# A change to a kernel

A Trainium2 kernel in raw Bass. Each change is traced through the code before it is run; then its result is given, and at the end why.

## The inputs

From the reference program:

~~~python
D_MODEL = 1024
BATCH = 1
SEQ = 512
DEPTH = 2
N_MIXERS = 2
SSM_GROUP = 16
SSM_GROUPS = D_MODEL // SSM_GROUP
SSM_STATE = 64
CONV_WIDTH = 3
FFN_HIDDEN = ((8 * D_MODEL + 3 * 256 - 1) // (3 * 256)) * 256
N_SSM_LAYERS = (DEPTH + 1) // 2
N_CONV_LAYERS = DEPTH // 2
RMS_EPS = 1e-6
DT_MIN = 1e-3
DT_MAX = 1e-1
N_ATTN_LAYERS = (DEPTH + 1) // 2
N_HGRN_LAYERS = DEPTH // 2
ATTN_HEAD_DIM = 64
ATTN_HEADS = D_MODEL // ATTN_HEAD_DIM
DILATED_PATTERNS = ((128, 1), (512, 4), (2048, 16))
N_GROUPS = len(DILATED_PATTERNS)
ROPE_THETA = 10000.0
HGRN_EXPAND = 128
HGRN_HEADS = D_MODEL // HGRN_EXPAND
HGRN_DK = HGRN_EXPAND
HGRN_DV = D_MODEL // HGRN_HEADS
HGRN_CHUNK = 64
D_FF = 4 * D_MODEL
LN_EPS = 1e-5
DEEPNORM_ALPHA = (2 * DEPTH) ** 0.25
DEEPNORM_BETA = (8 * DEPTH) ** -0.25
F32 = jnp.float32
_drawn_inputs = setup_inputs
def setup_inputs(seed=0):
    out = dict(first_inputs(seed))
    for name, value in second_inputs(seed + 1).items():
        if name != "x":
            out[name + "_2"] = value
    return out
def setup_inputs(seed=0):
    import zlib
    import numpy as np
    out = dict(_drawn_inputs(seed))
    spreads = {}
    factors = {'norm1_g': 4.498,
     'norm2_g': 6.319,
     'b_ada': 2.91,
     'ssm_a_re': 64.0,
     'ssm_a_im': 47.384,
     'ssm_log_step': 55.64,
     'ssm_b_re': 64.0,
     'ssm_b_im': 64.0,
     'ssm_c_re': 64.0,
     'ssm_c_im': 64.0,
     'final_g': 2.819,
     'hgrn_norm_g_2': 24.077,
     'lb_logits_2': 8.0}
    for name, (base, spread) in spreads.items():
        noise = np.random.default_rng([zlib.crc32(name.encode()), seed]).standard_normal(out[name].shape)
        drawn = base * np.exp(spread * noise) if base else spread * noise
        out[name] = __import__('jax').numpy.asarray(drawn.astype(out[name].dtype))
    for name, factor in factors.items():
        out[name] = (out[name] * factor).astype(out[name].dtype)
    return out
~~~

## The kernel

This version passes the check below. Parts that the changes do not touch are left out, as marked.

~~~python
import itertools
import math
from contextlib import ExitStack
import numpy as np
from concourse import mybir
from concourse.alu_op_type import AluOpType as ALU
F32 = mybir.dt.float32
F32R = mybir.dt.float32r
BF16 = mybir.dt.bfloat16
I32 = mybir.dt.int32
ACT = mybir.ActivationFunctionType
AX = mybir.AxisListType
P = 128
D = 1024
T = 512
KT = D // P
HALF = 4 * 512
FFN0 = 2816
FFN1 = 4096
DFF_CHUNKS0 = (8, 8, 6)
CL = 8
NC_S5 = T // CL
ALPHA = 4 ** 0.25
RMS_EPS, LN_EPS = 1e-6, 1e-5
N_ADA = 24
N_ADA_PE = 8
ADA2 = [8, 12, 13, 9, 14, 15, 10, 11, 16, 17, 18, 19] + list(range(20, 2 * N_ADA))
ADA2_END = (3, 7, 10, 12)
NEG = -1.0e30
KEY0 = (0, 0, 32, 64)
P_SSM = 0
P_FFN_A = P_SSM + 4
P_CONV = P_FFN_A + 17
P_CONVO = P_CONV + 8
P_FFN_B = P_CONVO + 2
P_ATTN = P_FFN_B + 17
P_ATTNO = P_ATTN + 24
P_FFN_C = P_ATTNO + 2
P_HGRN = P_FFN_C + 16
P_HGRNO = P_HGRN + 10
P_FFN_D = P_HGRNO + 2
N_PAIRS = P_FFN_D + 16
def hgrn_parts(un):
    p = P_HGRN
    if un == 0:
        return (p, 512, 0), (p, 512, 256), (p + 1, 256, 0)
    if un == 3:
        return (p + 8, 256, 0), (p + 9, 512, 0), (p + 9, 512, 256)
    return (p + 3 * un, 256, 0), (p + 3 * un + 1, 256, 0), (p + 3 * un - 1, 256, 0)
HB = ((6, 0), (6, 0), (6, 4), (6, 4))
HO = ((6, 2), (6, 2), (6, 4), (6, 4))
HG_Q_ACC = (2, 0, 0, 0)
H2 = T // 2
LAST = {1: P_FFN_A - 1, 2: P_CONV - 1, 3: P_FFN_B - 1, 4: P_ATTN - 1, 5: P_FFN_C - 1, 6: P_HGRN - 1, 7: P_FFN_D - 1, 8: N_PAIRS - 1}
LN_INDEX = {5: 0, 6: 1, 7: 2, 8: 3}
def half(h):
    return slice(h * H2, (h + 1) * H2)
def first_halved(n):
    return 6 if n == 1 else 4
def tiles_done(n, k, h):
    f = first_halved(n)
    before = 0 if n == 1 else 10 + 12 * (n - 2)
    return before + (k + 1 if k < f else f + h * (KT - f) + k - f + 1)
def squares_done(n, k, h):
    return 8 + tiles_done(n, k, h)
def square_adds_done(n, k, h):
    f = first_halved(n)
    before = 0 if n == 1 else 7 + 9 * (n - 2)
    return before + (k if k < f else f - 1 + h * (7 - f) + k - f + 1)
def halves_done(n, h):
    return 2 * (n - 1) + h + 1
def normed_done(n, k, h):
    return 16 * (n - 1) + 8 * h + k + 1
def norm_bank(n, h):
    return 4 * ((LAST[n] + 1 + h) % 2)
def half_width(p):
    if P_CONV <= p < P_CONVO:
        return (4 * 384, 4 * 384)
    if P_ATTN <= p < P_ATTNO:
        return (4 * 384, 4 * 384)
    if P_HGRN <= p < P_HGRNO:
        return (2048, 2048) if p in (P_HGRN, P_HGRNO - 1) else (1024, 1024)
    if p in (P_FFN_A + 15, P_FFN_A + 16, P_FFN_B + 15, P_FFN_B + 16):
        return (2048, 1024)
    return (2048, 2048)
def build(nc, xT, xU, cT, cC, adap, adaw, bada, norms, s5a, s5bc, s5d, wstream, convw, lnp, hgn, lbl,
          rot, masks, hmask, consts, jsel, gsel, out):
    with ExitStack() as ctx:
        masks = masks.bitcast(BF16)
        def sem(name):
            return ctx.enter_context(nc.semaphore(name))
# ... lines 92 to 115 stand in the diff
        Ft = sb("Ft", [P, 2, 2, 4, 8, 16], c=s5)
        etmp = sb("etmp", [P, 2, 8, 4, 16], c=s5)
        ftmp = sb("ftmp", [P, 2, 4, 8, 16], c=s5)
# ... lines 119 to 124 stand in the diff
        prmi = sb("prmi", [P, 32], I32, c=s5)
        XU = sb("XU", [P, 64, NC_S5], c=s5)
        BC = sb("BC", [P, 4, 32, 16], c=s5)
        RHO = sb("RHO", [P, 32, NC_S5], c=s5)
        CS = sb("CS", [P, 2, 32, NC_S5], c=s5)
        bada_s = sb("bada_s", [P, 48], c=s5)
        cs = sb("cs", [P, KT], c=s5)
        csb = sb("csb", [P, KT, 32], c=s5)
        arow = sb("arow", [P, T], c=s5)
        PH = sb("PH", [P, 7, 32], c=s5)
        SH = sb("SH", [P, 7, 32], c=s5)
        ct = sb("ct", [P, 2 * T], c=s5)
        GS = sb("GS", [P, P + 8], c=s5)
        ABg = sb("ABg", [P, 8, 16], c=s5)
        JS = sb("JS", [1, 8, P], c=s5)
        prm = sb("prm", [P, 24, 32], c=s5)
        AP_ = sb("AP_", [P, 2, 9, 32], c=s5)
        QP = sb("QP", [P, 2, 8, 32], c=s5)
        AB_f = sb("AB_f", [P, 2, KT], c=s5)
        FT = sb("FT", [P, 2, 4, P], c=s5)
        Kf = sb("Kf", [P, 8, 64], c=s5)
        u_s = sb("u_s", [P, 2, T], c=s5)
        U_s = sb("U_s", [P, 2, 8, NC_S5], c=s5)
        rt = sb("rt", [P, 2, 4 * NC_S5], c=s5)
        Xin = sb("Xin", [P, 2, 4, NC_S5 + 1], c=s5)
        Yi = sb("Yi", [P, 8, 4, 16], c=s5)
# ... lines 151 to 156 stand in the diff
        Wl = sb("Wl", [P, 2, 2 * HALF], F32R, c=ws)
        ws.close()
        WhA, WlA, QKb = [], [], []
        for w, name in ((WhA, "WhA"), (WlA, "WlA")):
            for s in range(2):
                w.append(sb(name + str(s), [P, 8 * 384], F32R))
                QKb.append(sb(name + "_QK" + str(s), [P, 2, T]))
        tmp = sb("tmp", [P, 4, T])
        nv = sb("nv", [P, 3, T])
        mu = sb("mu", [P, T])
        SQA = nv[:, 1, :]
        at = ExitStack()
        ROT = tmp[:, 2:4, :]
        MK = sb("MK", [P, 4, 512], BF16, c=at)
        QK = sb("QK", [P, 6, T], c=at)
        V0 = sb("V0", [P, 6, P], c=at)
        V12 = sb("V12", [P, 4, 2 * P], c=at)
        QKT = ([QKb[x // 2][:, x % 2, :] for x in range(6)], [QK[:, x, :] for x in range(6)])
        swp = (mu, Rn)
        Pr = (nv[:, 0, :], nv[:, 1, :])
        PT = (nv[:, 2, :], sq[:, 0, :])
        V0T = sq[:, 1, :]
        sm = sb("sm", [P, 2, 4], c=at)
        at.close()
        hg = ExitStack()
        HM = sb("HM", [P, 4, P], c=hg)
        RST = sb("RST", [P, T], c=hg)
        HQ, HKD, HKE, HS0, HS1 = (sb(n, [P, T], c=hg) for n in ("HQ", "HKD", "HKE", "HS0", "HS1"))
        Hq = (HQ, sq[:, 1, :])
        Hkd = (HKD, tmp[:, 1, :])
        Hke = (HKE, tmp[:, 2, :])
        Hf = (HS1, nv[:, 0, :])
        Hb = (HS0, tmp[:, 0, :])
        Heb = (tmp[:, 3, :], nv[:, 2, :])
        Hemb = (mu, nv[:, 1, :])
        HkT = (HS0, mu)
        Ham = (HS1, tmp[:, 0, :])
        Hv = (nv[:, 0, :], nv[:, 2, :])
        Hln = (nv[:, 1, :], HS0)
        Hr = (Rn, HS1)
        Hon = tmp[:, 3, :]
        HV = sb("HV", [P, 4, 256], c=hg)
        SS = sb("SS", [P, 7, P], c=hg)
        hg.close()
        cv = ExitStack()
        CVb = sb("CVb", [P, 2 + T], c=cv)
        adab = sb("adab", [P, 2, HALF], c=cv)
# ... lines 204 to 209 stand in the diff
        ada_pe, rho_done = sem("ada_pe"), sem("rho_done")
        x_in = sem("x_in")
        xu_in = sem("xu_in")
        late_in = sem("late_in")
        raw_in = [sem("raw_in0"), sem("raw_in1")]
        ada2_in = [sem("ada2_in0"), sem("ada2_in1")]
        ada2_used, c2_in, c2_act = sem("ada2_used"), sem("c2_in"), sem("c2_act")
        split_h = sem("split_h")
        split_l = sem("split_l")
        acc_ready = sem("acc_ready")
        free_act = sem("free_act")
        free_dve = sem("free_dve")
        out_done = sem("out_done")
        v_ord = sem("v_ord")
        a_ord = sem("a_ord")
        nm_x = sem("nm_x")
        nm_sq = sem("nm_sq")
        nm_sa = sem("nm_sa")
        nm_mm = sem("nm_mm")
        nm_xs = sem("nm_xs")
        nm_mean = sem("nm_mean")
        nm_v = sem("nm_v")
        nm_r0 = sem("nm_r0")
        nm_t = sem("nm_t")
        nm_h = sem("nm_h")
        nm_l = sem("nm_l")
        nm_xb = sem("nm_xb")
        acc_half = sem("acc_half")
        class Order:
            def __init__(self, eng, s):
                self.eng, self.s, self.n = eng, s, 0
            def step(self, ins):
                ins.then_inc(self.s, 1)
                self.n += 1
            def sync(self):
                self.eng.wait_ge(self.s, self.n)
            def link(self, ins):
                self.step(ins)
                self.sync()
        s5_s = {n: sem("s5_" + n) for n in (
            "fir", "mods", "cact", "ab", "sel", "rn", "ru", "abu", "tab", "e", "f", "tr", "ftc", "kx", "kf", "inc",
            "xin", "inter", "yi", "y", "gh", "gl", "xr", "us", "xu", "u", "f1", "row", "col", "rnp", "bb", "nc", "prm_a", "prm_v")}
        lb_diff, lb_done = sem("lb_diff"), sem("lb_done")
        hid_t = sem("hid_t")
        hid_f = sem("hid_f")
        hid_h = sem("hid_h")
        hid_l = sem("hid_l")
        at_s = {n: sem("at_" + n) for n in (
            "swap",
            "qf",
            "swf",
            "qk",
            "v0t",
            "v0x",
            "v0",
            "v",
            "s",
            "max",
            "p",
            "pn",
            "pt",
            "ptc",
            "o",
            "otl")}
        def by_block(a, f):
            return a[:, 256 * f:256 * f + 256].rearrange("p (b r n) -> p r b n", b=4, r=2)
        def by_class2(a, f):
            return a[:, 256 * f:256 * f + 256].rearrange("p (r b n) -> p r b n", r=2, b=4)
        def w_part(w, wa, p, h, n):
            if P_ATTN <= p < P_ATTNO:
                return wa[p % 2][:, h * n:(h + 1) * n]
            return w[:, p % 2, h * HALF:h * HALF + n]
        def w_high(p, h, n):
            return w_part(Wh, WhA, p, h, n)
        def w_low(p, h, n):
            return w_part(Wl, WlA, p, h, n)
        def attn_bank(un, i):
            return (11 * un + i) % 4
        hg_s = {n: sem("hg_" + n) for n in (
            "sf",
# ... lines 290 to 307 left out
            "sq",
# ... lines 309 to 330 left out
        def _(sp):
# ... lines 332 to 334 left out
            sp.dma_start(cst[:, 0:3 * P], consts[:, :]).then_inc(cst_in, 16)
# ... lines 336 to 338 left out
            for i in range(4):
                sp.dma_start(ada_land[i][:, :], adap[2 + i]).then_inc(land_in[i], 16)
            for dst, src in ((BM[:, :, :], hmask[:, 4 * P + T:].rearrange("p (x n) -> p x n", x=2)), (NRM[:, :, :], norms), (bada_s[:, :], bada[:, 0:48]),
# ... lines 342 to 347 left out
            for dst, src in ((LNP[:, :, :], lnp), (CW[:, :, :], convw), (HG[:, :], hgn), (LB[:, 0:2, :], lbl)):
                sp.dma_start(dst, src).then_inc(late_in, 16)
            def load(p, widths):
                for h in range(2):
# ... lines 352 to 355 left out
                    sp.dma_start(raw[:, h, 0:widths[h]], wstream[p][:, h * HALF:h * HALF + widths[h]]).then_inc(raw_in[h], 16)
# ... lines 357 to 390 left out
        def _(pe):
            mm = nc.tensor.matmul
            def norm_sums(n, h):
# ... lines 394 to 396 left out
                mm(PS[:, b, c], ones_d, SQA[:, c], start=True, stop=False)
                if ln is not None:
                    pe.wait_ge(nm_xs, 2 * ln + h + 1)
                    mm(PS[:, b + 1, c], ones_d, nv[:, 0, c], start=True, stop=False)
                    mm(PS[:, b + 1, c], ones_d, X[:, KT - 1, c], start=False, stop=True).then_inc(nm_mean, 1)
                pe.wait_ge(nm_sq, squares_done(n, 7, h))
                mm(PS[:, b, c], ones_d, sq[:, 1, c], start=False, stop=True).then_inc(nm_mm, 1)
            pe.wait_ge(cst_in, 16)
            for k in range(KT):
                pe.wait_ge(nm_sq, k + 1)
                mm(PS[:, 7, :], ones_d, sq[:, k % 2, :], start=k == 0, stop=k == KT - 1).then_inc(nm_mm, 1)
            pe.wait_ge(s5_s["cact"], 1)
            for k in range(N_ADA_PE):
                if 2 <= k < 6:
                    pe.wait_ge(land_in[k - 2], 16)
                    w = ada_land[k - 2][:, :]
# ... lines 413 to 419 left out
            for j in range(4):
                last = mm(PS[:, 4, 4 * j:4 * j + 4], arow[:, j * P:(j + 1) * P], ident.rearrange("p (a x) -> p a x", a=4)[:, :, 0], start=True, stop=True)
# ... lines 422 to 424 left out
            rr = Rn[0:1, :].rearrange("p (c j) -> p j c", j=CL)
# ... lines 426 to 428 left out
            def s5_transposes(t, c):
# ... lines 430 to 432 left out
                for i in range(4):
                    last = nc.tensor.transpose(PS[:, 1, i * P:(i + 1) * P], Ft[:, t % 2, c, i, :, :].rearrange("p j h -> p (j h)"), ident)
# ... lines 435 to 471 left out
            for t in range(KT):
# ... lines 473 to 501 left out
                for j in range(CL):
                    for e in range(2):
                        r = slice(64 * e, 64 * e + 64)
                        last = mm(yp[r, :, j], Yi[r, j, :, :].rearrange("p g h -> p (g h)"), ident[r, 64 * e:64 * e + 64],
# ... lines 506 to 512 left out
            def product(p, s, kt, nt, xh, xl, by_k=False, ready=None, lead=4):
                wait_pair(p)
                w = nt * P
                def one(k, m):
                    if ready is not None and m == 0:
                        ready(k)
                    c0 = (k // 4) * HALF + (k % 4) * w + m * P
# ... lines 520 to 536 left out
            def first_product(p, nt, n, lead):
                wait_pair(p)
                s, w = p % 2, nt * P
                def one(k, m, c):
                    c0 = (k // 4) * HALF + (k % 4) * w + m * P
# ... lines 542 to 593 left out
            def last_product(p, n, kt):
                wait_pair(p)
                s = p % 2
                for h in range(2):
                    c = half(h)
                    for i, m in enumerate((0, 2, 1, 3) if n == 1 else range(4)):
                        o = half_tile(p, h, i)
                        for k in range(kt):
                            c0 = (k // 4) * HALF + (k % 4) * 512 + m * P
# ... lines 603 to 676 left out
            def attn_value_blocks(un):
                pe.wait_ge(at_s["v0t"], 2 * un + 2)
                for i, firsts in ((9, (0, 64)), (10, (32,))):
                    attn_free(un, i)
                    for w, n0 in enumerate(firsts):
                        for hf in range(2):
                            j = 2 * w + hf
                            c0 = 256 * hf + 2 * n0
                            last = nc.tensor.transpose(PS[:, attn_bank(un, i), j * P:(j + 1) * P], V0T[:, c0:c0 + P], ident)
# ... lines 686 to 706 left out
            def transposes(un, r):
                for h in range(2):
                    pe.wait_ge(at_s["pn"], 8 * un + 2 * r + h + 1)
                    for j in range(4):
                        last = nc.tensor.transpose(PS[:, 4 + h, j * P:(j + 1) * P], Pr[h][:, j * P:(j + 1) * P], ident)
# ... lines 712 to 757 left out
            def out_part(m, k):
                c0 = (k // 4) * HALF + (k % 4) * 512 + m * P
# ... lines 760 to 782 left out
            def hg_tile(part, m, bank, ks, inc=0):
                p, w, c = part
                s = p % 2
                for k in ks:
                    c0 = (k // 4) * HALF + (k % 4) * w + c + m * P
# ... lines 788 to 793 left out
            def hg_values(part, r, bank, inc=0):
# ... lines 795 to 798 left out
                for k in range(KT):
                    c0 = (k // 4) * HALF + (k % 4) * w + c
# ... lines 801 to 805 left out
            def hg_transposes(un):
                pe.wait_ge(hg_s["v"], un + 1)
                for h in range(2):
                    pe.wait_ge(hg_s["ke"], 2 * un + h + 1)
                    for r in range(4):
                        last = nc.tensor.transpose(PS[:, HB[un][h] + 1, r * P:(r + 1) * P], Hke[h][:, r * P:(r + 1) * P], ident)
# ... lines 812 to 842 left out
            def hg_mean(un, h):
                pe.wait_ge(hg_s["sq"], 2 * un + h + 1)
                mm(PS[:, HO[un][h] + 1, :], ones_h, sq[:, h, :], start=True, stop=True).then_inc(hg_s["ms"], 1)
# ... lines 846 to 901 left out
            def hg_out_part(m, k):
                c0 = (k // 4) * HALF + (k % 4) * 512 + m * P
# ... lines 904 to 930 left out
        def _(act):
            o = Order(act, a_ord)
            A = nc.scalar.activation
            def squares(n, ks, h=None):
                c = slice(0, T) if h is None else half(h)
                for k in ks:
# ... lines 937 to 944 left out
                    A(SQA if n and k == 0 else sq[:, k % 2, c], X[:, k, c], ACT.Square).then_inc(nm_sq, 1)
            def rsqrt_estimate(n, h):
# ... lines 947 to 949 left out
                A(Rn[:, c], nv[:, 1, c], ACT.Exp, scale=-0.5).then_inc(nm_r0, 1)
# ... lines 951 to 1020 left out
            nc.scalar.copy(PS[:, 2, :], Rn[:, :]).then_inc(s5_s["rnp"], 1)
# ... lines 1022 to 1086 left out
            def shift1(k):
                return MODS[:, 24 + k:25 + k]
# ... lines 1089 to 1136 left out
            norm(2, lambda k: MODS[:, 48 + k:49 + k])
            act.wait_ge(lb_diff, 1)
            o.link(A(LB[:, 3, :], LB[:, 2, :], ACT.Sigmoid, scale=-1.0))
            A(LB[:, 2, :], LB[:, 2, :], ACT.Sigmoid).then_inc(lb_done, 1)
# ... lines 1141 to 1154 left out
            norm(3, lambda k: MODS[:, 72 + k:73 + k])
# ... lines 1156 to 1225 left out
            norm(5, lambda k: LNP[:, 1, k:k + 1])
# ... lines 1227 to 1235 left out
            norm(6, lambda k: LNP[:, 3, k:k + 1])
# ... lines 1237 to 1274 left out
            def hg_core(un, p2, p3):
# ... lines 1276 to 1281 left out
                for h in range(2):
                    g = 2 * un + h
                    act.wait_ge(hg_s["o"], g + 1)
                    A(sq[:, h, :], PS[:, HO[un][h], :], ACT.Square).then_inc(hg_s["sq"], 1)
# ... lines 1286 to 1310 left out
            norm(7, lambda k: LNP[:, 5, k:k + 1])
            sq_relu(P_FFN_D)
            norm(8, lambda k: LNP[:, 7, k:k + 1])
        @block.vector
        def _(dve):
# ... lines 1316 to 1440 left out
            STT(Rn[:, :], yv[:, :], 1.5, PS[:, 5, :], ALU.add, ALU.mult).then_inc(s5_s["rn"], 1)
# ... lines 1442 to 1504 left out
            link(TT(MODS[:, 0:16].rearrange("p (a j) -> p j a", a=4), PS[:, 4, 0:16].rearrange("p (j a) -> p j a", j=4),
                    bada_s[:, 0:16].rearrange("p (a j) -> p j a", a=4), ALU.add))
            step(V_.tensor_copy(AB_f[:, 1, :], MODS[:, 0:8]))
            link(STT(AB_f[:, 0, :], MODS[:, 8:16], 1.0, NRM[:, 0, :], ALU.add, ALU.mult))
# ... lines 1509 to 1540 left out
            def ada2(a):
                dve.wait_ge(ada2_in[a % 2], 16 * (a // 2 + 1))
                for m in range(2):
                    w = adab[:, a % 2, m * D:(m + 1) * D]
                    x = 2 * ADA2[a] + m
                    ins = STT(w, w, 1.0, c_act2[:, :], ALU.mult, ALU.mult, accum_out=MODS[:, x:x + 1])
# ... lines 1547 to 1550 left out
            def add_square(n, k, h=0):
# ... lines 1552 to 1556 left out
                TT(SQA[:, c], SQA[:, c], sq[:, k % 2, c], ALU.add).then_inc(nm_sa, 1)
            for j in range(4):
# ... lines 1559 to 1566 left out
                link(TT(MODS[:, 16 + 2 * j:18 + 2 * j], MODS[:, 16 + 2 * j:18 + 2 * j], bada2[:, 2 * j:2 * j + 2], ALU.add))
                if j == 3:
                    link(TT(MODS[:, 24:40], MODS[:, 24:40], bada2[:, 8:24], ALU.add))
                    link(STT(AM[:, 1, :], MODS[:, 32:40], 1.0, NRM[:, 1, :], ALU.add, ALU.mult))
# ... lines 1571 to 1578 left out
                for m in range(2):
# ... lines 1580 to 1582 left out
                    STT(tmp[:, 2 + m, :], v, MODS[:, 16 + t:17 + t], tmp[:, m, :], ALU.mult, ALU.mult).then_inc(hid_f, 1)
# ... lines 1584 to 1586 left out
            def gated_tile(m, h):
                p, t, c = P_SSM + 3, 6 + m, half(h)
                dve.wait_ge(hid_t, 6 + 2 * h + m + 1)
                STT(tmp[:, 2 + m, c], half_tile(p, h, 2 * m), MODS[:, 16 + t:17 + t], tmp[:, m, c], ALU.mult, ALU.mult).then_inc(hid_f, 1)
                dve.wait_ge(hid_f, 6 + 2 * h + m + 1)
                TT(X[:, t, c], X[:, t, c], tmp[:, 2 + m, c], ALU.add).then_inc(nm_x, 1)
            NORM = {
                1: (lambda k: AM[:, 1, k:k + 1], lambda k: MODS[:, 24 + k:25 + k], RMS_EPS),
                2: (lambda k: AM[:, 2, k:k + 1], lambda k: MODS[:, 48 + k:49 + k], RMS_EPS),
                3: (lambda k: AM[:, 3, k:k + 1], lambda k: MODS[:, 72 + k:73 + k], RMS_EPS),
                4: (lambda k: NRM[:, 4, k:k + 1], None, RMS_EPS),
                5: (lambda k: LNP[:, 0, k:k + 1], lambda k: LNP[:, 1, k:k + 1], LN_EPS),
                6: (lambda k: LNP[:, 2, k:k + 1], lambda k: LNP[:, 3, k:k + 1], LN_EPS),
                7: (lambda k: LNP[:, 4, k:k + 1], lambda k: LNP[:, 5, k:k + 1], LN_EPS),
                8: (lambda k: LNP[:, 6, k:k + 1], lambda k: LNP[:, 7, k:k + 1], LN_EPS)}
            AHEAD = 3
            def rstd(n, h):
# ... lines 1604 to 1617 left out
                newton(Rn[:, c], nv[:, 2, c], nv[:, 0, c], nv[:, 1, c])
            def scaled(n, k, h):
# ... lines 1620 to 1622 left out
                if n in LN_INDEX:
# ... lines 1624 to 1627 left out
                    STT(t, t, gain(k), Rn[:, c], ALU.mult, ALU.mult).then_inc(nm_t, 1)
                elif bias is None:
                    STT(X[:, k, c], X[:, k, c], gain(k), Rn[:, c], ALU.mult, ALU.mult).then_inc(nm_t, 1)
                else:
                    STT(t, X[:, k, c], gain(k), Rn[:, c], ALU.mult, ALU.mult).then_inc(nm_t, 1)
# ... lines 1633 to 1748 left out
            def gated(g2):
                return lambda k, ps, c: STT(X[:, k, c], ps, MODS[:, g2 + k:g2 + k + 1], X[:, k, c], ALU.mult, ALU.add)
            def swiglu(p0, g2, n):
                p = p0
                for tiles in DFF_CHUNKS0:
                    for j in range(tiles // 2):
# ... lines 1755 to 1758 left out
                        if p == P_FFN_A + 1:
                            dve.wait_ge(ada2_used, 16)
                            link(TT(MODS[:, 40:48], MODS[:, 40:48], bada2[:, 24:32], ALU.add))
                        p += 1
                    for d in range(2):
                        if tiles == DFF_CHUNKS0[2] and d == 1:
                            if n == 2:
                                dve.wait_ge(ada2_used, len(ADA2))
                                link(TT(MODS[:, 48:96], MODS[:, 48:96], bada2[:, 32:80], ALU.add))
                                for i, c0 in ((2, 56), (3, 80)):
                                    link(STT(AM[:, i, :], MODS[:, c0:c0 + 8], 1.0, NRM[:, i, :], ALU.add, ALU.mult))
# ... lines 1770 to 1777 left out
            def gated2(g2):
                def add(k, ps, c):
                    for m in range(2):
                        STT(X[:, k + m, c], ps[:, m, :], MODS[:, g2 + k + m:g2 + k + m + 1], X[:, k + m, c], ALU.mult, ALU.add).then_inc(nm_x, 1)
# ... lines 1782 to 1821 left out
            TT(LB[:, 2, :], LB[:, 1, :], LB[:, 0, :], ALU.subtract).then_inc(lb_diff, 1)
            link(V_.memset(CVb[:, 0:2], 0.0))
            for j in range(8):
# ... lines 1825 to 1831 left out
                link(TS(tmp[:, 3, :], CVb[:, 2:], CW[:, 2, j:j + 1], None, ALU.mult))
                link(STT(tmp[:, 3, :], CVb[:, 1:T + 1], CW[:, 1, j:j + 1], tmp[:, 3, :], ALU.mult, ALU.add))
                link(STT(tmp[:, 3, :], CVb[:, 0:T], CW[:, 0, j:j + 1], tmp[:, 3, :], ALU.mult, ALU.add))
# ... lines 1835 to 1908 left out
            def hg_gates(un):
                for h in range(2):
                    g = 2 * un + h
                    lb, oml = LB[:, 2, g:g + 1], LB[:, 3, g:g + 1]
# ... lines 1913 to 1961 left out
            def hg_normed(un, h):
# ... lines 1963 to 1967 left out
                STT(Hon[:, :], Hkd[h][:, :], HG[:, g:g + 1], Hr[h][:, :], ALU.mult, ALU.mult).then_inc(hg_s["on"], 1)
# ... lines 1969 to 2053 left out
def layout(x, c, norm1_g, norm2_g, w_ada, b_ada, ssm_a_re, ssm_a_im, ssm_log_step, ssm_b_re, ssm_b_im, ssm_c_re, ssm_c_im,
# ... lines 2055 to 2067 left out
    a["adap"] = np.ascontiguousarray(np.asarray(w_ada)[0][:, 0:HALF].reshape(KT, P, HALF))
    wa1 = np.asarray(w_ada).transpose(0, 2, 1).reshape(2 * N_ADA, 2, P, D).transpose(0, 2, 1, 3).reshape(2 * N_ADA, P, HALF)
# ... lines 2070 to 2084 left out
    def add(w):
# ... lines 2086 to 2088 left out
        blk = np.zeros((P, 2, HALF), f)
        blk[:, 0, :4 * n] = w[:, 0:4].reshape(P, -1)
        blk[:, 1, :(k - 4) * n] = w[:, 4:].reshape(P, -1)
        pairs.append(blk.reshape(P, 2 * HALF))
# ... lines 2093 to 2193 left out
~~~

## The check

Each version is built for the chip and then run in the instruction-level simulator with its race detector on. The run must end, and the outputs must be finite and agree with the reference within bounds. A version can fail by a data race, a semaphore race, a deadlock, NaN or inf, wrong values, a read of memory that it has not written, or a refusal by the build. The simulator fills memory that was never written with NaN and refuses most reads of bytes that still belong to an earlier tile.

## Change 1, to the kernel above

~~~diff
--- before.py
+++ after.py
@@ -92,24 +92,21 @@
         def sb(name, shape, dt=F32, c=ctx):
             return c.enter_context(nc.sbuf_tensor(name, shape, dt))
         X = sb("X", [P, KT, T])
+        cst = sb("cst", [P, 3 * P + 4])
+        ident, ones_d, ones_h = cst[:, 0:P], cst[:, P:2 * P], cst[:, 2 * P:3 * P]
+        NRM = sb("NRM", [P, 5, KT])
+        sq = sb("sq", [P, 2, T])
+        Rn = sb("Rn", [P, T])
         land = ExitStack()
-        ada_land = [sb("ada_land" + str(i), [P, HALF], c=land) for i in range(4)]
+        ada_land = [sb("ada_land" + str(i), [P, HALF], c=land) for i in range(2)]
+        sb("gap_land", [P, 4, KT], c=land)
+        ada_land += [sb("ada_land" + str(i), [P, HALF], c=land) for i in range(2, 4)]
         land.close()
         Gh = sb("Gh", [P, KT, T], F32R)
+        LB = sb("LB", [P, 4, KT])
         Gl = sb("Gl", [P, KT, T], F32R)
         raw = sb("raw", [P, 2, HALF])
-        cst = sb("cst", [P, 3 * P + 4])
-        ident, ones_d, ones_h = cst[:, 0:P], cst[:, P:2 * P], cst[:, 2 * P:3 * P]
-        MODS = sb("MODS", [P, 96])
-        NRM = sb("NRM", [P, 5, KT])
-        AM = sb("AM", [P, 4, KT])
-        LNP = sb("LNP", [P, 8, KT])
-        CW = sb("CW", [P, 3, KT])
-        HG = sb("HG", [P, KT])
-        LB = sb("LB", [P, 4, KT])
         S5D = sb("S5D", [P, KT])
-        sq = sb("sq", [P, 2, T])
-        Rn = sb("Rn", [P, T])
         PS = ctx.enter_context(nc.psum_tensor("PS", [P, 8, 512], F32))
         s5 = ExitStack()
         Et = sb("Et", [P, 2, 2, 8, 4, 16], c=s5)
@@ -119,6 +116,7 @@
         nC = sb("nC", [P, 2, 32, 16], c=s5)
         Bb = sb("Bb", [P, 2, 2, 64], c=s5)
         pad = sb("pad", [P, 384], c=s5)
+        sb("gap5", [P, 8], c=s5)
         AB_U = sb("AB_U", [P, 8, 16], c=s5)
         S5A = sb("S5A", [P, 3, 32], c=s5)
         BM = sb("BM", [P, 2, 64], c=s5)
@@ -151,6 +149,7 @@
         yv = sb("yv", [P, T], c=s5)
         s5.close()
         Hh = sb("Hh", [P, KT, T], F32R)
+        sb("gap", [P, 8])
         Hl = sb("Hl", [P, KT, T], F32R)
         ws = ExitStack()
         Wh = sb("Wh", [P, 2, 2 * HALF], F32R, c=ws)
@@ -204,6 +203,11 @@
         c_act2 = sb("c_act2", [P, D], c=cv)
         bada2 = sb("bada2", [P, 80], c=cv)
         cv.close()
+        HG = sb("HG", [P, KT])
+        MODS = sb("MODS", [P, 96])
+        LNP = sb("LNP", [P, 8, KT])
+        AM = sb("AM", [P, 4, KT])
+        CW = sb("CW", [P, 3, KT])
         consts_in = sem("consts_in")
         s5a_in, bc_in, c_in, cst_in = sem("s5a_in"), sem("bc_in"), sem("c_in"), sem("cst_in")
         land_in = [sem("land_in" + str(i)) for i in range(4)]
~~~

### Trace

1. The diff, in order.
 - `cst`, `NRM`, `sq`, `Rn` move from after `raw` to right after `X`.
 - `ada_land` is split two and two around `gap_land` [P,4,8].
 - `LB` goes between `Gh` and `Gl`; `MODS`, `AM`, `LNP`, `CW`, `HG` leave the early area.
 - `gap5` [P,8] enters s5 after `pad`.
 - `gap` [P,8] enters between `Hh` and `Hl`.
 - `HG`, `MODS`, `LNP`, `AM`, `CW` are allocated after `cv.close()`. No semaphore, bank or instruction changes.

2. Does the landing area now hit something live? `ada_land0..1` take 2 x 8192 = 16384 B, `gap_land` 128 B, `ada_land2..3` 16384 B. After `land.close()`, `Gh` is 16384 B, `LB` 4*8*4 = 128 B, `Gl` 16384 B. `LB` lands exactly on `gap_land`, and `Gh`/`Gl` on the same landing tiles as before. The early `LB` DMA therefore touches no `ada_land` byte. This place closes on equal sizes.

3. Does the s5 overlay still line up? In bytes from `Et`: `Et` 8192, `Ft` 16384, `etmp` 20480, `ftmp` 24576, `nC` 28672, `Bb` 29696, `pad` 31232, `gap5` 31264, `AB_U` 31776, `S5A` 32160, `BM` 32672, `prmi` 32800. `XU` starts at 32800. On the other side, `Hh` ends at 16384, `gap` at 16416, `Hl` at 32800, so `Wh` starts at 32800 as well. `Wh` covers `XU`, `BC`, `RHO` (16384 + 8192 + 8192 = 32768), as before. `Wl` starts at `CS`, as before.

4. Within `Hl` the tiles slide 32 B: tile 5 is now 26656..28704 and takes the first 32 B of `Bb`, which belonged to tile 6. The lines that write `Hl` are left out, so a finer order cannot be checked; this remains a minor doubt.

5. Where do the five moved tensors go? `at.close()`, `hg.close()` and `cv.close()` each give back what follows `mu`; the kernel depends on that, as `MK`, `HM` and `CVb` all start there. An `sb(...)` after `cv.close()` starts there too. From `XU`: `Wh` and `Wl` end at 65536, `tmp` at 73728, `nv` at 79872, `mu` at 81920. So `HG` is 81920..81952, `MODS` ..82336, `LNP` ..82592, `AM` ..82720, `CW` ..82816. They are long-lived, yet sit in the shared area.

6. What in s5 occupies those bytes? From `XU`: `CS` ends 49152, `bada_s` 49344, `cs` 49376, `csb` 50400, `arow` 52448, `PH` 53344, `SH` 54240, `ct` 58336, `GS` 58880, `ABg` 59392, `JS` 63488, `prm` 66560, `AP_` 68864, `QP` 70912, `AB_f` 70976, `FT` 75072, `Kf` 77120, `u_s` 81216, `U_s` 85312. Slot 0 of `U_s` is 8*64*4 = 2048 B, 81216..83264, and holds all five tensors.

7. Are the accesses ordered? SP issues `sp.dma_start(dst, src).then_inc(late_in, 16)` for `LNP`, `CW`, `HG` and `LB` near the start. Formerly these had private bytes, so nobody in S5 needed `late_in`. `U_s` slot 0 is filled for t = 0 and refilled at t = 2, 4, 6. No printed S5 line waits on `late_in`; its writer and the `late_in` waits are in omitted lines. The Trainium skill's DMA page says that only the full completion increment shows the data has landed, so the `LNP` load's place in SP's queue alone gives no order here.

8. `MODS` meets the same slot. DVE writes `MODS[:, 0:16]`, then `AB_f` is made; `gated_tile` later reads `MODS[:, 16 + t:17 + t]`. Meanwhile `U_s` traffic uses those bytes across engines, with waits designed for `U_s` alone.

9. Later phases collide as well. `CVb` is 81920..83976: `V_.memset(CVb[:, 0:2], 0.0)` hits `HG`, and filling `CVb` covers `MODS` and `CW` while `TS(..., CW[:, 2, j:j + 1], ...)` reads taps. `MK` (4096 B) covers `LNP` before `norm(5)` reads `LNP[:, 1, k:k + 1]`. Even in a lucky order, the gains and taps would be overwritten.

10. Space is no issue: the early part shrinks by 896 B, the two 32 B gaps share one overlay, and the tail fits under the `cv` top.

11. Weighing: the landing and `Hh`/`Hl` hunks hold. The late allocation is the fault. The parameter DMAs and `U_s` in S5 touch shared bytes long before values are compared, with no printed order, so a data race is the forecast; wrong values come second.

Verdict before the run: it fails with a data race (chance of passing: 5 in 100).

### Result

The version failed with a data race.

~~~text
RaceCondition: Single-core race (core 0)
WRITE(U_s) without proper synchronization with prior op WRITE(LNP) that updates late_in to 16, but this WRITE only waited on late_in >= 0. The prior op is SDMA packets on HWDGE queue of SP (qSPDynamicHW) engines 0,1,2,3,4,5,6,7,8,9,10,11,12,13,14,15 (#20 on engine 0).
Prior Instruction I-74 :  SP DMACopy out=[dt.float32@LNP_set:[[64, 128], [1, 64]]] in=[dt.float32@lnp_set:[[64, 128], [1, 64]]] queue=qSPDynamicHW mode=Copy oob_is_err=True cce_op=AluOpType.bypass single_packet=False ant_dge_precooked=True  update:S[late_in]+=16
Current Instruction I-19069 : DVE TensorTensor wait:S[xu_in]>=16 out=[dt.float32@U_s_set:[[1024, 128], [1, 512]]] in=[dt.float32@XU_set:[[4096, 128], [1, 512]], dt.float32@PS_set+448:[[4096, 128], [0, 8], [1, 64]]] op=AluOpType.mult  update:S[s5_xu]++1
~~~

## Trying a fix

Steps 5 to 7 found it: the DVE TensorTensor I-19069 writes `U_s` slot 0 over `LNP`, whose DMA I-74 raises `late_in` to 16 while the write waited on 0. The five long-lived tensors need private bytes through every phase, so all move before `s5` opens, curing step 9 too.

~~~diff
--- before.py
+++ after.py
@@ -108,4 +108,9 @@
         raw = sb("raw", [P, 2, HALF])
         S5D = sb("S5D", [P, KT])
+        HG = sb("HG", [P, KT])
+        MODS = sb("MODS", [P, 96])
+        LNP = sb("LNP", [P, 8, KT])
+        AM = sb("AM", [P, 4, KT])
+        CW = sb("CW", [P, 3, KT])
         PS = ctx.enter_context(nc.psum_tensor("PS", [P, 8, 512], F32))
         s5 = ExitStack()
@@ -204,9 +209,4 @@
         bada2 = sb("bada2", [P, 80], c=cv)
         cv.close()
-        HG = sb("HG", [P, KT])
-        MODS = sb("MODS", [P, 96])
-        LNP = sb("LNP", [P, 8, KT])
-        AM = sb("AM", [P, 4, KT])
-        CW = sb("CW", [P, 3, KT])
         consts_in = sem("consts_in")
         s5a_in, bc_in, c_in, cst_in = sem("s5a_in"), sem("bc_in"), sem("c_in"), sem("cst_in")
~~~

The five tensors lie below `Et`, outside every overlay, so neither `U_s` nor the later `CVb`, `HM` or `MK` can touch them. Everything after them shifts equally by 896 B. The attention peak becomes about 212,750 B per partition, 32 B above the passing kernel's and roughly 240 B below 208 KiB. The remaining risk is the 32 B slide of `Hl` over `ftmp`, `nC` and `Bb`, which the first race may have hidden. A pass is likely. Chance of passing: 82 in 100.

The patched version passed the check.

The run confirms that private bytes for the five tensors remove the overlap; the patched version was not run on a chip. The patch cures the fault and adds no wait. It gives up the placement behind `cv.close()` and with it the smaller early part: `HG`, `MODS`, `LNP`, `AM` and `CW` are early again, after `S5D`. The gaps stay and passed together, so neither is proven alone.

## Why change 1 failed

Of two writes to the same bytes, the later one must be ordered after the earlier one. For a DMA that order can start from a wait for its full semaphore count, made by the writing engine or by an engine that the write is itself ordered after. The message reports that the `U_s` write had no such order on `late_in`. Before change 1 the bytes of `LNP` were its own, so the S5 lines needed no wait for its load.

A chip would be harmed, though this is not run: even if the DMA lands long before, `U_s` overwrites `LNP` before `norm(5)` reads `LNP[:, 1, k:k + 1]`. A wait alone would not save the data.

The trace in hindsight. The forecast was right, and by the real cause. Steps 5 and 6 decided it by placing the tail inside slot 0 of `U_s`, and step 7 set the early load against that slot.

Step 7 rested on left-out lines for the `late_in` waits; the message settles this for the DVE write. Step 4's doubt about the 32 B of `Bb` is settled for the simulator only, since the patched version keeps `gap` and `gap5` and passed. Step 9's second fault (`CVb` and `MK` over the tail) is absent there, because the five tensors lie below `Et`. Whether it alone would fail was not run.

To carry over. When a long-lived tensor is moved behind closed allocation stacks, compute its bytes against every closed overlay, early ones included, and check both the load's ordering and whether its data survives until the last read.
